# A change to a kernel

A Trainium2 kernel in Tile. Each change is traced through the code before it is run; then its result is given, and at the end why.

## The inputs

From the reference program:

~~~python
D_MODEL = 1024
BATCH = 1
SEQ = 1024
DEPTH = 1
MIX_WIDTH = D_MODEL
HG_WIDTH = MIX_WIDTH // 2
HG_HEAD_DIM = 128
HG_HEADS = HG_WIDTH // HG_HEAD_DIM
GL_WIDTH = MIX_WIDTH - HG_WIDTH
GL_HEADS = 4
GL_DV = GL_WIDTH // GL_HEADS
GL_DK = GL_DV // 2
GL_QK = GL_HEADS * GL_DK
GATE_RANK = 16
GATE_TAU = 16.0
CHUNK = 16
N_GROUPS = 8
EXPERTS_PER_GROUP = 8
N_EXPERTS = N_GROUPS * EXPERTS_PER_GROUP
TOP_K = 2
D_EXPERT = D_MODEL // 2
MOE_BLOCK = 128
DEEPNORM_ALPHA = (2.0 * DEPTH) ** 0.25
DEEPNORM_BETA = (8.0 * DEPTH) ** -0.25
LN_EPS = 1e-5
IN_SPLITS = (HG_WIDTH, HG_WIDTH, HG_WIDTH, HG_WIDTH, GL_QK, GL_QK, GL_WIDTH, GATE_RANK, GL_WIDTH)
IN_COLS = sum(IN_SPLITS)
kernel_name = 'hymba_hgrn2_gla_hmoe_deepnorm'
_drawn_inputs = setup_inputs
def setup_inputs(seed: int = 0) -> dict:
    key = jax.random.key(seed)
    ks = jax.random.split(key, 20)
    L = DEPTH
    f32 = jnp.float32
    def nrm(k, shape, scale):
        return jax.random.normal(k, shape, f32) * scale
    col_scale = jnp.concatenate([jnp.full((n,), DEEPNORM_BETA if i in (2, 6) else 1.0, f32)
                                 for i, n in enumerate(IN_SPLITS)])
    return {
        'x': nrm(ks[0], (BATCH, SEQ, D_MODEL), 1.0),
        'w_in': nrm(ks[1], (L, D_MODEL, IN_COLS), D_MODEL ** -0.5) * col_scale,
        'w_a2': nrm(ks[2], (L, GATE_RANK, GL_QK), GATE_RANK ** -0.5),
        'b_a': nrm(ks[3], (L, GL_QK), 0.1),
        'lb_logits': nrm(ks[4], (L + 1, HG_WIDTH), 0.5),
        'norm_h': 1.0 + nrm(ks[5], (L, HG_WIDTH), 0.02),
        'norm_g': 1.0 + nrm(ks[6], (L, GL_WIDTH), 0.02),
        'w_out': nrm(ks[7], (L, MIX_WIDTH, D_MODEL), MIX_WIDTH ** -0.5 * DEEPNORM_BETA),
        'ln1_g': 1.0 + nrm(ks[8], (L, D_MODEL), 0.02),
        'ln1_b': nrm(ks[9], (L, D_MODEL), 0.02),
        'w_group_router': nrm(ks[10], (L, D_MODEL, N_GROUPS), D_MODEL ** -0.5),
        'w_expert_router': nrm(ks[11], (L, D_MODEL, N_EXPERTS), D_MODEL ** -0.5),
        'w_gate': nrm(ks[12], (L, N_EXPERTS, D_MODEL, D_EXPERT), D_MODEL ** -0.5 * DEEPNORM_BETA),
        'w_up': nrm(ks[13], (L, N_EXPERTS, D_MODEL, D_EXPERT), D_MODEL ** -0.5 * DEEPNORM_BETA),
        'w_down': nrm(ks[14], (L, N_EXPERTS, D_EXPERT, D_MODEL), D_EXPERT ** -0.5 * DEEPNORM_BETA),
        'ln2_g': 1.0 + nrm(ks[15], (L, D_MODEL), 0.02),
        'ln2_b': nrm(ks[16], (L, D_MODEL), 0.02),
    }
def setup_inputs(seed=0):
    import zlib
    import numpy as np
    out = dict(_drawn_inputs(seed))
    spreads = {}
    factors = {'w_a2': 2.684,
     'b_a': 6.441,
     'norm_h': 8.0,
     'norm_g': 8.0,
     'ln1_g': 2.947,
     'ln1_b': 2.803,
     'ln2_g': 2.863,
     'ln2_b': 2.858}
    for name, (base, spread) in spreads.items():
        noise = np.random.default_rng([zlib.crc32(name.encode()), seed]).standard_normal(out[name].shape)
        drawn = base * np.exp(spread * noise) if base else spread * noise
        out[name] = __import__('jax').numpy.asarray(drawn.astype(out[name].dtype))
    for name, factor in factors.items():
        out[name] = (out[name] * factor).astype(out[name].dtype)
    return out
~~~

## The kernel

This version passes the check below. Parts that the changes do not touch are left out, as marked.

~~~python
from contextlib import ExitStack
from types import SimpleNamespace
import numpy as np
import concourse.bass as bass
import concourse.tile as tile
from concourse import mybir
from concourse._compat import with_exitstack
F32 = mybir.dt.float32
F32R = mybir.dt.float32r
BF = mybir.dt.bfloat16
I32 = mybir.dt.int32
AF = mybir.ActivationFunctionType
# ... lines 13 to 16 left out
D = 1024
NT = T // 128
KT = D // 128
# ... lines 20 to 23 left out
GP = 4
NG = NE // (2 * GP)
# ... lines 26 to 42 left out
    c[:, C_SL128:C_SL128 + 128] = p[None, :]
    c[:, C_TOK:C_TOK + 8] = 128 * np.arange(8)[None, :] + p[:, None] + 1
    c[:, C_TOKN:C_TOKN + 8] = c[:, C_TOK:C_TOK + 8] - BIG
    c[:, C_I8:C_I8 + 8] = np.arange(8)[None, :]
    c[:, C_BLK:C_BLK + NOV] = np.arange(NOV)[None, :]
    return c
@with_exitstack
def mixer_moe_kernel(ctx: ExitStack, tc: tile.TileContext, x_in, xT_in, wf_in, wv_in, wvg_in, wa2_in,
                     cols_in, wout_in, ln_in, wr_in, wg_in, wu_in, wd_in, const_in, out):
    nc = tc.nc
    npair = NE // 2
    V, S, G, PE = nc.vector, nc.scalar, nc.gpsimd, nc.tensor
    cpool = ctx.enter_context(tc.tile_pool(name="consts", bufs=1))
    voap = ctx.enter_context(tc.tile_pool(name="voa", bufs=1))
    dram = ctx.enter_context(tc.tile_pool(name="dram", bufs=1, space=bass.MemoryType.DRAM))
    cst = cpool.tile([128, C_MSK], F32, name="cst")
    cols = cpool.tile([128, 66], F32, name="cols")
    ident = cst[:, C_ID:C_ID + 128]
    VO = [voap.tile([128, NT, 4, 128], F32, name="VO0"), None]
    def vo(ts, h):
# ... lines 63 to 68 stand in the diff
        pad = dict(padded_shape=[128, 2 * NT])
        ve = pool.tile([128, n], F32, name=nm + "ve", **pad)
        V.tensor_scalar(ve, var, EPS, None, op0=OP.add)
        y = pool.tile([128, n], F32, name=nm + "y", **pad)
        t = pool.tile([128, n], F32, name=nm + "t", **pad)
        V.tensor_scalar(t.bitcast(I32), ve.bitcast(I32), 1, None, op0=OP.logical_shift_right)
        V.tensor_scalar(y.bitcast(I32), t.bitcast(I32), -1.0, float(0x5F3759DF), op0=OP.mult, op1=OP.add)
        for _ in range(3):
            V.tensor_tensor(t, y, y, OP.mult)
            V.scalar_tensor_tensor(t, t, -0.5, ve, op0=OP.mult, op1=OP.mult)
            V.scalar_tensor_tensor(y, t, 1.5, y, op0=OP.add, op1=OP.mult)
        return y
    def after(a, b, reason, kind=mybir.DependencyClass.Sync):
        tc.add_manual_dep(a.ins, b.ins.name, mybir.DependencyInfo(kind, mybir.DependencyReason.DATA), reason=reason)
    def order(a, b, reason):
        after(a, b, reason, mybir.DependencyClass.NoSync)
    xpool = tc.alloc_tile_pool(name="xT", bufs=1, side="right")
    xh = xpool.tile([128, KT, T], F32R, name="xh")
    xl = xpool.tile([128, KT, T], F32R, name="xl")
# ... lines 88 to 114 left out
    queue, wts, heads = [], {}, []
    done, count, cur, limit = [0], [0], [None], [0]
    def weights(i, parts=2):
        if queue[i][0] is None:
# ... lines 119 to 124 left out
        def part(j):
            ks = slice(j * m, j * m + m)
            raw = wst.tile([128, m, 128], F32, name="wr", bufs=2)
            nc.sync.dma_start(raw, queue[i][0][:, ks])
# ... lines 129 to 131 left out
    def block(i):
        hi, lo = wts.pop(i)
        pieces = queue[i + 1][2](i + 1) if i + 1 < len(queue) else []
        made = 0
        for n in range(2):
            ps = ps_proj.tile([128, 512], F32, name="pp")[:hi.shape[-1]]
            ts = slice(n * 512, (n + 1) * 512)
            for k in range(KT):
                terms = [(hi, xh), (hi, xl)] + ([(lo, xh)] if lo is not None else [])
                for j, (w, x_) in enumerate(terms):
# ... lines 142 to 146 left out
                    if k == KT - 1 and j == len(terms) - 1:
                        queue[i][1](ps, ts)
                    yield
        for _, piece in pieces:
            piece()
    free, whole = set(), []
    def homes_of(g, j):
        if g < 2:
            if j == 0:
                whole[:] = [voap.tile([128, KT, 512], F32R, name="VO1")]
# ... lines 157 to 161 left out
    def v_weights(i):
        g, src = queue[i][3], queue[i][0]
# ... lines 164 to 176 left out
    def v_block(i):
        w = wts.pop(i)
        g = queue[i][3]
        if g == 2:
            VO[1] = voap.tile([128, NT, 4, 128], F32, name="VO1")
        pieces = queue[i + 1][2](i + 1)
        made = 0
        for b in range(NT // 2):
            ps = ps_proj.tile([128, 2, 256], F32, name="pp")
            for half in range(2):
                for t in range(2):
                    ts = slice((2 * b + t) * 128, (2 * b + t + 1) * 128)
                    for k in range(4 * half, 4 * half + 4):
# ... lines 190 to 201 left out
        for _, p_ in pieces:
            p_()
    def step():
        if cur[0] is None:
            if done[0] == limit[0]:
                return False
            cur[0] = (v_block if queue[done[0]][3] is not None else block)(done[0])
        try:
            next(cur[0])
# ... lines 211 to 216 left out
    def fill(n):
        end = count[0] + n
        while count[0] < end and step():
            pass
    def need(i):
        while done[0] <= i and step():
            pass
# ... lines 224 to 248 left out
    def put(name, src, evac):
        at[name] = len(queue)
        queue.append((src, evac, weights, None))
# ... lines 252 to 255 left out
    def put_v(g):
        at[f"v{g}"] = len(queue)
        queue.append(((wv_in[g] if g < 3 else wvg_in)[:, :, 0:256], None, v_weights, g))
# ... lines 259 to 274 left out
    def first_blocks():
# ... lines 276 to 284 left out
        def load_w(E, w, i):
            E.dma_start(raw[w][:, ks(i)], queue[w][0][:, ks(i)])
# ... lines 287 to 307 left out
        nc.sync.dma_start(cols, cols_in)
        nc.sync.dma_start(cst, const_in[:, :C_MSK])
        for i in range(2):
# ... lines 311 to 316 left out
            if i == 0:
                order(c, early_x, "x goes first")
        for i in range(2):
            for q in range(4):
                order(lower(q, i, 2), up, "the upper parts go first")
# ... lines 322 to 324 left out
        banks = [[ps_proj.tile([128, 512], F32, name="pp") for _ in range(2)] for _ in range(2)]
        def products(n, w, k, own, cs=slice(0, 512)):
# ... lines 327 to 331 left out
            else:
                PE.matmul(banks[n][w], hi[:, k], xl[:, k, ts], start=False, stop=(k == KT - 1))
                if k == KT - 1:
                    out_ = queue[w][1](banks[n][w], ts)
                    if n == w == 0:
                        order(out_, cast, "x goes first")
        for c0, c1 in ((0, 128), (128, 256), (256, 512)):
            for k in range(KT)[ks(0)]:
                products(0, 0, k, True, slice(c0, c1))
        for own in (True, False):
            for i in range(2):
                for w in range(own and i == 0, 2):
                    for k in range(KT)[ks(i)]:
                        products(0, w, k, own)
        for w in range(2):
            for own in (True, False):
                for k in range(KT):
                    products(1, w, k, own)
        done[0] = 2
        for _, piece in v_weights(2):
            piece()
    def setup():
        ac = g1.tile([128, 512], F32, name="acc")
        mskf, gar = ac[:, 0:160], ac[:, 256:384].rearrange("p (k n) -> p k n", n=16)
# ... lines 356 to 361 stand in the diff
        V.tensor_tensor(sm, cols[:, 0:4], cols[:, 4:8], OP.max)
        V.tensor_tensor(e0, cols[:, 0:4], sm, OP.subtract)
        V.tensor_tensor(e1, cols[:, 4:8], sm, OP.subtract)
        S.activation(e0, e0, AF.Exp)
        S.activation(e1, e1, AF.Exp)
        V.tensor_tensor(e1, e0, e1, OP.add)
        V.reciprocal(e1, e1)
        V.tensor_tensor(lb, e0, e1, OP.mult)
        V.tensor_scalar(oml, lb, -1.0, 1.0, op0=OP.mult, op1=OP.add)
        V.tensor_copy(mski, mskf)
        V.tensor_copy(msk0, mskf[:, 0:32])
        for t_ in Ab:
            G.memset(t_, 0.0)
        G.memset(ones, 1.0)
        S.copy(gahl[:, :, 0:16], gar)
        V.tensor_tensor(gahl[:, :, 16:32], gar, gahl[:, :, 0:16], OP.subtract)
    ready = {}
    carried = []
    def prepare(u):
        k, q = kq[u]
        lg = g1.tile([128, T], F32, name="lg")
        P = g1.tile([128, T], F32, name="P")
        ready[u] = q, k, lg, P
        if u < 4:
            V.tensor_scalar(k, k, oml[:, u:u + 1], lb[:, u:u + 1], op0=OP.mult, op1=OP.add)
            S.activation(lg, k, AF.Ln)
            yield
            V.tensor_scalar(k, k, -1.0, 1.0, op0=OP.mult, op1=OP.add)
        else:
            p = u - 4
            ba = cols[:, 8 + p:9 + p]
            e = g2.tile([128, T], F32, name="d")
            for n in range(4):
                ts = slice(n * 256, (n + 1) * 256)
                zp_ = bank()[:, 0:256]
                r = slice(32 * n, 32 * n + 32)
                PE.matmul(zp_, wa2[r, p * 128:(p + 1) * 128], gaT[r], start=True, stop=True)
                S.activation(e[:, ts], zp_, AF.Abs, bias=ba)
                V.tensor_scalar(lg[:, ts], zp_, ba, 0.0, op0=OP.add, op1=OP.min)
                if n % 2:
                    yield
            S.activation(e, e, AF.Exp, scale=-1.0)
            S.activation(e, e, AF.Ln, bias=1.0)
            G.tensor_tensor(lg, lg, e, OP.subtract)
        yield
        for c in range(NT):
            cs = slice(c * 128, (c + 1) * 128)
            V.tensor_tensor_scan(P[:, cs], ones, lg[:, cs], 0.0, OP.mult, OP.add)
            if c % 2:
                yield
    def second(a, li):
        return a.rearrange("p c (n two h) -> p c n two h", two=2, h=1 << li)[:, :, :, 1] if li else a
    def gla(u):
# ... lines 415 to 422 left out
        def masked(sps, li):
            for hh in range(nh):
                if li == 0:
                    V.tensor_tensor(acc[:, hh], sps[hh], msk0[:, None, :].to_broadcast([128, NT, 32]), OP.mult)
                else:
                    m = second(mski[:, None, 32 * li:32 * li + 32], li)
                    V.copy_predicated(second(acc[:, hh], li), m.to_broadcast([128, NT, 16 >> li, 1 << li]),
# ... lines 430 to 433 left out
        def level(li):
# ... lines 435 to 449 left out
            else:
# ... lines 451 to 454 left out
                V.tensor_tensor(b4(e), b4(P), Pv[:, :, 0, h - 1:h].to_broadcast([128, nb, 2 * h]), OP.subtract)
# ... lines 456 to 460 left out
        def scores(li):
            Kt, Qt = kqs.pop(li)
            if li < 5:
# ... lines 464 to 471 left out
                if li == 4:
                    for hh in range(nh):
                        for j in range(4):
                            d_ = slice(32 * j, 32 * j + 32)
                            (G.tensor_copy if hh == 0 else S.copy)(A[hh][d_, :, d_], acc[d_, hh])
# ... lines 477 to 507 left out
        def decayed_q():
# ... lines 509 to 511 left out
            order(V.tensor_copy(gdec, QI.rearrange("p (c i) -> p c i", i=128)[:, :, 127]), made[6], "scores go first")
            order(V.tensor_tensor(QI, q, QI, OP.mult), made[6], "scores go first")
        def decayed_k():
            d = dd["k"] = g1.tile([128, T], F32, name="lg")
            dd["KLt"] = g1.tile([128, NT, 128], F32, name="KLt")
            V.tensor_tensor(d.rearrange("p (c i) -> p c i", i=128), Pc, Pc[:, :, 127:128].to_broadcast([128, NT, 128]),
                            OP.subtract)
            decay = S.activation(d, d, AF.Exp, scale=-sc)
            if h0 == 0:
                order(decay, heads[-1], "the next weights go first")
            order(V.tensor_tensor(d, k, d, OP.mult), made[4], "scores go first")
        def turn_k(half):
            tp = bank4()
            for i in range(4):
                c = half * 4 + i
                PE.transpose(tp[:, i], dd["k"][:, c * 128:(c + 1) * 128], ident)
            S.copy(dd["KLt"][:, half * 4:half * 4 + 4], tp)
        def states():
            ups = [bank4() for _ in range(2)]
# ... lines 531 to 541 left out
        def outputs(half):
            if not osb:
                osb.extend(g2.tile([128, NT, 128], F32, name="osb") for _ in range(nh))
                ssq.append(small.tile([128, 2, NT], F32, name="ssq")[:, :nh])
            ops = [bank4() for _ in range(nh)]
            for i in range(4):
                c = 4 * half + i
                for hh in range(nh):
                    if c:
                        PE.matmul(ops[hh][:, i], dd["QI"][rows[hh], c * 128:(c + 1) * 128], St[rows[hh], c - 1],
                                  start=(i == (half == 0)), stop=False)
            for i in range(4):
                c = 4 * half + i
                for hh in range(nh):
                    PE.matmul(ops[hh][:, i], A[hh][:, c], vo(c, h0 + hh), start=False, stop=(i == 3))
            for hh in range(nh):
                for i in range(4):
                    junk = small.tile([128, 128], BF, name="junk")
                    c = 4 * half + i
                    S.activation(junk, ops[hh][:, i], AF.Square, accum_out=ssq[0][:, hh, c:c + 1])
                V.tensor_copy(osb[hh][:, 4 * half:4 * half + 4], ops[hh])
        def norm():
# ... lines 564 to 566 left out
            for hh in range(nh):
                V.tensor_tensor(osb[hh], osb[hh], rs[:, hh, :, None].to_broadcast([128, NT, 128]), OP.mult)
        def turn_o(hh):
            gain = cols[:, 10 + h0 + hh:11 + h0 + hh]
            for half in range(2):
                tp = bank4()
                for i in range(4):
                    PE.transpose(tp[:, i], osb[hh][:, half * 4 + i], ident)
                V.tensor_scalar(vo(slice(half * 4, half * 4 + 4), h0 + hh), tp, gain, None, op0=OP.mult)
        return SimpleNamespace(level=level, scores=scores, decayed_q=decayed_q, decayed_k=decayed_k, turn_k=turn_k,
                               states=states, outputs=outputs, norm=norm, turn_o=turn_o, nh=nh, v=f"v{h0 // 2}")
    def mixer():
        limit[0] = at["g6"]
        for i in range(12):
            PE.matmul(zp, zt[:, 0:128], zt, start=True, stop=True)
        first_blocks()
        setup()
        for _ in prepare(0):
            pass
        old, un = None, gla(0)
        for li in range(3):
            un.level(li)
# ... lines 589 to 595 stand in the diff
            un.level(3)
            un.level(4)
            un.decayed_k()
            fill(18 if two else 26)
            un.scores(1)
            un.level(5)
            if two:
                fill(18)
            un.scores(2)
            un.level(6)
            un.decayed_q()
            free.add(u)
            fill(18 if two else 26)
            if old:
                old.turn_o(0)
            un.scores(3)
            if two:
                fill(18)
                if old.nh == 2:
                    old.turn_o(1)
                for half in range(2):
                    un.turn_k(half)
            un.scores(4)
            fill(18 if two else 26)
            if not two:
                for half in range(2):
                    un.turn_k(half)
            un.scores(5)
            un.scores(6)
# ... lines 625 to 652 stand in the diff
    tb = ctx.enter_context(tc.tile_pool(name="tables", bufs=1, reuse_waits="tile"))
    rank = tb.tile([128, NT, 2], F32, name="rank")
    gatev = tb.tile([128, NT, 2], F32, name="gatev")
    oh12 = tb.tile([128, 2, NT, NE], BF, name="oh12")
    oh1, oh2 = oh12[:, 0], oh12[:, 1]
    msum = tb.tile([128, NE], F32, name="msum")
    trib = tb.tile([128, 128], BF, name="trib")
    oneb = tb.tile([128, 128], BF, name="oneb")
    V.tensor_copy(trib, cst[:, C_TRI:C_TRI + 128])
    V.memset(oneb, 1.0)
    V.memset(msum, 0.0)
    first_slot = lambda n: cst[0:n, C_I8:C_I8 + 8, None].to_broadcast([n, 8, 8])
    V.tensor_copy(msum[0:1].rearrange("p (g e) -> p g e", g=8), first_slot(1))
    gidx = tb.tile([128, 2 * NG], I32, name="gidx")
    rtok = tb.tile([128, 2 * NG], F32, name="rtok")
    sidx = tb.tile([128, 2], I32, name="sidx")
    places = tb.tile([128, NE // 2], F32, name="places")
    place = tb.tile([128, 128], BF, name="place")
    by_place = cst[:, C_SL128:C_SL128 + 128].rearrange("p (k j h q) -> p h k q j", k=2, j=4, h=2)
# ... lines 672 to 678 left out
    def load_wout(k, raws, bufs=None):
        for c in range(0, D, 512):
# ... lines 681 to 685 left out
    W1N, W2N = 4, 4
    w2p = ctx.enter_context(tc.tile_pool(name="w2", bufs=W2N, reuse_waits="tile"))
    for k in range(0, KT, 2):
        wt = w2p.tile([128, 2, 2, D], F32R, name="w2u")
# ... lines 690 to 692 left out
    def split(t, half):
        ot = VO[half][:, t].rearrange("p h d -> p (h d)")
# ... lines 695 to 697 left out
        G.tensor_tensor(ol, ot, oh, OP.subtract)
        return oh, ol
    with tc.tile_pool(name="wor", bufs=4, reuse_waits="tile") as wor:
# ... lines 701 to 703 left out
    fill(1000)
    psA.close()
    wst.release()
    xpool.release()
    rp = b1.enter_context(tc.tile_pool(name="rp", bufs=2, reuse_waits="tile"))
    sp2 = b1.enter_context(tc.tile_pool(name="sp2", bufs=2, reuse_waits="tile"))
    wr = rp.tile([128, KT, 72], F32, name="wr", bufs=1)
    S.dma_start(wr, wr_in)
    w1p = ctx.enter_context(tc.tile_pool(name="w1", bufs=W1N, side="right", reuse_waits="tile"))
    preR = tc.alloc_tile_pool(name="preR", bufs=1, side="right", reuse_waits="tile")
    rows = preR.tile([128, 4, 2, 512], F32, name="w3u")
    rt = [rows[:, t] for t in range(4)]
    rt += [VO[0][:, 2 * t:2 * t + 2].rearrange("p a h d -> p a (h d)") for t in range(4)]
    units = []
    for e in range(0, NE, 2):
        units += [(w_, e + (b ^ (e // 2 % 2))) for w_ in (wg_in, wu_in, wd_in) for b in range(2)]
    NU = 6 * npair
    utile = {}
    def load_unit(i):
        if i >= NU:
# ... lines 724 to 735 stand in the diff
            pend.append((t, sv))
            return None
        cuts = (0, 1, 2, 3) if i == NU - 1 else (0, 4, 6, KT) if i == NU - 3 else (0, 2, 4) if src is wd_in else (0, 4, KT)
        both = pend[-1], (t, sv)
        for a_, b_ in zip(cuts, cuts[1:]):
            for t_, s_ in both:
                d = nc.sync.dma_start(t_[:, a_:b_], s_[:, a_:b_])
        for n in range(2) if i == NU - 1 else ():
            for t_, s_ in both:
                ns = slice(n * 512, (n + 1) * 512)
# ... lines 746 to 753 stand in the diff
    ps_h = psB.enter_context(tc.tile_pool(name="ps_h", bufs=4, space=PSUM))
    ps_xt = psB.enter_context(tc.tile_pool(name="ps_xt", bufs=2, space=PSUM))
    ps_l = psB.enter_context(tc.tile_pool(name="ps_l", bufs=1, space=PSUM))
    ps_t = psB.enter_context(tc.tile_pool(name="ps_t", bufs=1, space=PSUM))
    tabp = ps_t.tile([128, NE], F32, name="tabp")
    def router(t):
        lt = lgt.pop(t)
        el = lt[:, 8:72].rearrange("p (g e) -> p g e", g=8)
        tl = lambda n, w, d=F32: sp2.tile([128, w], d, name=n)
        gm, gi = tl("gm", 8), tl("gi", 8, mybir.dt.uint32)
        V.max(gm, lt[:, 0:8])
        V.max_index(gi, gm, lt[:, 0:8])
        og = tl("og", 8)
        V.tensor_tensor(og, cst[:, C_I8:C_I8 + 8], gi[:, 0:1].to_broadcast([128, 8]), OP.not_equal)
        sel = sp2.tile([128, 8, 8], F32, name="sel")
        V.scalar_tensor_tensor(sel, og[:, :, None].to_broadcast([128, 8, 8]), -3e38, el, op0=OP.mult, op1=OP.add)
        sl = sel.rearrange("p g e -> p (g e)")
        em, ei = tl("em", 8), tl("ei", 8, mybir.dt.uint32)
        V.max(em, sl)
        V.max_index(ei, em, sl)
        rtop[t] = V.tensor_tensor(oh12[:, :, t], expert[:, None, :].to_broadcast([128, 2, NE]),
                                  ei[:, 0:2, None].to_broadcast([128, 2, NE]), OP.is_equal)
# ... lines 776 to 779 left out
        count = lambda: V.tensor_tensor(msum, msum, m, OP.add)
        fin = tl("fin", 1)
        order(V.tensor_tensor(fin, ei[:, 1:2], ei[:, 0:1], OP.is_gt), mop, "the ranks' product goes first")
# ... lines 783 to 786 left out
        def gates(behind=None):
# ... lines 788 to 799 left out
            if behind:
                for o in ops:
                    order(o, behind, "the rows that are to be fetched go first")
# ... lines 803 to 806 left out
    def ranks(t, E=V):
# ... lines 808 to 813 left out
        wide = lambda a: a[:, :, None, None].to_broadcast([128, 2, 2, 32])
# ... lines 815 to 825 left out
        V.tensor_tensor(so, slots[:, None, :].to_broadcast([128, 2, CAP]),
                        rank[:, t, :, None].to_broadcast([128, 2, CAP]), OP.is_equal)
# ... lines 828 to 845 left out
    def w_out(t, half, ohl, behind=None):
        oh, ol = ohl
        hpt[t] = [ps_h.tile([128, 512], F32, name="hp") for _ in range(2)]
        for part, n in [(i, n) for i in range(2) for n in range(2)] if behind else [(None, 0), (None, 1)]:
            hp = hpt[t][n]
            ns = slice(n * 512, (n + 1) * 512)
            for i in range(4) if part is None else (2 * part, 2 * part + 1):
                k = 4 * half + i
# ... lines 854 to 857 left out
                if behind and i == 1 - n:
                    order(end, behind, "the router of the tile before goes first")
# ... lines 860 to 863 left out
    def norm1(t):
# ... lines 865 to 869 left out
        first = t % 2 == 0 and t < NT - 2
        if first:
            mvs[t + 1] = sp2.tile([128, 2, 2], F32, name="mv", bufs=2)
        mv2 = mvs[t + 1] if first else mvs.pop(t) if t < NT - 2 else sp2.tile([128, 1, 2], F32, name="mv1", bufs=2)
        V.bn_aggr(mv2[:, 0 if first else mv2.shape[1] - 1], st.rearrange("p a b -> p (a b)"))
        if first:
# ... lines 876 to 880 left out
        V.tensor_scalar(ve, var, EPS, None, op0=OP.add)
        V.tensor_scalar(g.bitcast(I32), ve.bitcast(I32), 1, None, op0=OP.logical_shift_right)
        V.tensor_scalar(hv, var, EPS, -0.5, op0=OP.add, op1=OP.mult)
        V.tensor_scalar(nrs.bitcast(I32), g.bitcast(I32), -1.0, float(0x5F3759DF - 2 ** 31), op0=OP.mult, op1=OP.add)
        for _ in range(3):
# ... lines 886 to 895 left out
    def scaled_rows(t):
        r = rt[t]
        rs, nm, _ = stats[t]
# ... lines 899 to 901 left out
    def logits(t):
        r = rt[t]
        tps = []
        for half in range(2):
            tp = ps_xt.tile([128, 4, 128], F32, name="xtp")
            for i in range(4):
                PE.transpose(tp[:, i], r[:, half, i * 128:(i + 1) * 128], ident)
            tps.append(tp)
        lp = (ps_h.tile([128, 512], F32, name="hp") if t > NT - 3 else ps_l.tile([128, 72], F32, name="lp"))[:, :72]
        for half in range(2):
            xt = rp.tile([128, 4, 128], F32, name="xt", bufs=2)
            S.copy(xt, tps[half])
            for i in range(4):
                c = half * 4 + i
                end = PE.matmul(lp, xt[:, i], wrg[:, c], start=(c == 0), stop=(c == KT - 1))
        rs, nm, _ = stats[t]
# ... lines 918 to 920 left out
        else:
            G.tensor_tensor(lg, csb[:, 0], nm.to_broadcast([128, 72]), OP.mult)
            G.tensor_tensor(lg, lg, csb[:, 1], OP.add)
        V.scalar_tensor_tensor(lg, lp, rs, lg, op0=OP.mult, op1=OP.add)
# ... lines 925 to 927 left out
    xa, xb = [rp.tile([128, 4, 128], F32, name="xt", bufs=2).rearrange("p a b -> p (a b)") for _ in range(2)]
    lnc = cols[:, 18:34].rearrange("p (a k) -> p a k", a=2)
    wrb = [x_[:, 0:288].rearrange("p (k n) -> p k n", n=72) for x_ in (xa, xb)]
    for i, w_ in enumerate(wrb):
        ks = slice(4 * i, 4 * i + 4)
        V.tensor_tensor(w_, wr[:, ks], lnc[:, 1, ks, None].to_broadcast([128, 4, 72]), OP.mult)
# ... lines 934 to 936 left out
    V.tensor_tensor(wrg, wr, lnc[:, 0, :, None].to_broadcast([128, KT, 72]), OP.mult)
# ... lines 938 to 954 left out
    for i in range(2):
        after(load_unit(i), ld, "the first rows of x go before weights that are needed later")
    for t in range(NT):
# ... lines 958 to 960 left out
        if t == 2:
            load_unit(2)
        if t == 4:
            load_unit(3)
# ... lines 965 to 973 left out
    for i in (6, 7):
        load_unit(i)
    stored = set()
    for t in range(NT):
        last = t == NT - 1
        second = split(t, 1)
        if last:
            load_unit(10)
# ... lines 982 to 999 left out
        if t == 4:
            load_unit(4)
    for i in (8, 9):
        load_unit(i)
# ... lines 1004 to 1006 left out
    rows_of = {(0, 0): xgs[0], (0, 1): xgs[1], (1, 0): xgs[2]}
    ln1, ln2 = [], []
    gates = router(t)
    for i, o in enumerate(ranks(t - 1, G)):
        order(o, newton[-6 + 2 * i], "between the steps of the last tile's norm")
        order(newton[-5 + 2 * i], o, "between the steps of the last tile's norm")
# ... lines 1013 to 1018 left out
    first = V.tensor_scalar(sidx, tokf[:, 0:2], -1.0, None, op0=OP.add)
    gates(first)
    so, rhs = rst[t]
    V.tensor_tensor(rhs[:, :, :, 1], oh12[:, :, t].rearrange("p j (a b) -> p j b a", b=2),
                    gatev[:, t, :, None, None].to_broadcast([128, 2, 2, 32]), OP.mult)
    gt = ps_l.tile([128, 72], F32, name="lp")[:, 0:32]
    table_part(1, gt)
    order(V.tensor_copy(gcol, tabp[:, 32:64]), first, "the rows that are to be fetched go first")
    tabs = V.tensor_tensor(gcol, gcol, gt, OP.add)
    own = tb.tile([128, NE // 2], F32, name="own")
    order(V.tensor_tensor(own, noff, tokf, OP.add), tabs, "the tables go first")
    fin = tb.tile([128, NE // 2], BF, name="fin")
    V.tensor_scalar(fin, own, BIG, None, op0=OP.is_lt)
    infront = tb.tile([128, NE // 2], BF, name="infront")
    quads = lambda a_: a_.rearrange("p (g q) -> p g q", q=GP)
# ... lines 1034 to 1036 left out
    V.tensor_copy(rtok.rearrange("p (g c) -> p g c", c=2)[:, :, 1], quads(own)[:, :, GP - 1])
    V.tensor_scalar(gidx.rearrange("p (g c) -> p g c", c=2)[:, :, 1], quads(own)[:, :, GP - 1], -1.0, None, op0=OP.add)
# ... lines 1039 to 1042 left out
    ps_c = mp.enter_context(tc.tile_pool(name="ps_c", bufs=4, space=PSUM))
    ps_x = mp.enter_context(tc.tile_pool(name="ps_x", bufs=2, space=PSUM))
    m1 = ctx.enter_context(tc.tile_pool(name="m1", bufs=1, reuse_waits="tile"))
    for xg in (xgs[2], xgs[0]):
        G.memset(xg, 0.0)
    mw = ctx.enter_context(tc.tile_pool(name="mw", bufs=2, reuse_waits="tile"))
    preL = tc.alloc_tile_pool(name="preL", bufs=1, reuse_waits="tile")
    def gather(dst, idx):
        return G.indirect_dma_start(out=dst, out_offset=None, in_=x1d,
                             in_offset=bass.IndirectOffsetOnAxis(ap=idx, axis=0),
                             bounds_check=T - 1, oob_is_err=False)
    def scatter(dst, idx, src, rows):
        return G.indirect_dma_start(out=dst, out_offset=bass.IndirectOffsetOnAxis(ap=idx, axis=0),
                             in_=src, in_offset=None, bounds_check=rows - 1, oob_is_err=False)
    def turned(products, halves, dst=None):
        xt = (xts if dst is None else dst).rearrange("p (c s) -> p c s", c=KT)
        for half in halves:
            tp = ps_x.tile([128, 4, 128], F32, name="tp")
            for i in range(4):
                products(tp[:, i], half * 4 + i)
            for i in range(4):
                c = half * 4 + i
                S.activation(xt[:, c], tp[:, i], AF.Identity, bias=cols[:, 42 + c:43 + c], scale=cols[:, 34 + c:35 + c])
        return xt
    def transposed(src, dst=None):
        sv = src.rearrange("p (k c) -> p c k", c=KT)
        return turned(lambda o, c: PE.transpose(o, sv[:, c], ident), (0, 1), dst)
# ... lines 1070 to 1079 left out
    def hidden(sg, ahead=()):
        hp = ps_x.tile([128, 4, 128], F32, name="tp")
        sv = sg.rearrange("p (k c) -> p c k", c=4)
        for c in range(4):
            PE.transpose(hp[:, c], sv[:, c], ident)
        hT = mw.tile([128, 4, 128], F32, name="hT", bufs=1)
        turn = ends["turn"] = V.tensor_copy(hT, hp)
        for o in ahead:
            order(o, turn, "the hidden rows go first")
        return hT
    def hidden_halves(sg):
        sv = sg.rearrange("p (k c) -> p c k", c=4)
        hT = mw.tile([128, 4, 128], F32, name="hT", bufs=1)
        for half, copy in enumerate((V.tensor_copy, S.copy)):
            cs = slice(2 * half, 2 * half + 2)
            hp = ps_x.tile([128, 2, 128], F32, name="tp")
            for i in range(2):
                PE.transpose(hp[:, i], sv[:, 2 * half + i], ident)
# ... lines 1098 to 1103 left out
    def norm2(o, stats_of, w, root=None):
# ... lines 1105 to 1118 left out
        for _ in range(1 if root else 3):
# ... lines 1120 to 1123 left out
        return V.scalar_tensor_tensor(o, o, rs, w[1], op0=OP.mult, op1=OP.add)
# ... lines 1125 to 1138 left out
    def gained(E, o):
        first = E.tensor_tensor(o, o, ln1[0], OP.mult)
        E.tensor_tensor(o, o, ln1[1], OP.add)
        return first
    def spread_in(col, w=None):
        n = col.shape[-1]
        w = mw.tile([128, n, 128], F32, name="sg", bufs=1) if w is None else w.rearrange("p (a b) -> p a b", a=n)
        V.tensor_tensor(w, ident[:, None, :].to_broadcast([128, n, 128]), col[:, :, None].to_broadcast([128, n, 128]),
                        OP.mult)
        return w
    def spread_out(w, name, pool):
        n = w.shape[1]
        tp = ps_x.tile([128, n, 128], F32, name="tp")
        PE.matmul(tp.rearrange("p a b -> p (a b)"), one1.to_broadcast([128, 128]), w.rearrange("p a b -> p (a b)"),
# ... lines 1153 to 1156 left out
    def slot_tokens(g):
        return spread_out(spread_in(tokf[:, GP * g:GP * g + GP]), "trow", mw)
# ... lines 1159 to 1163 left out
        V.scalar_tensor_tensor(places, tp, 1.0, fin, op0=OP.add, op1=OP.mult)
    def first_rows(g):
        for _ in first_rows_of(g):
            pass
    def first_rows_of(g):
        tp = ps_x.tile([128, 1], F32, name="tp")
        for q in range(GP - 1):
            col = slice(GP * g + q, GP * g + q + 1)
# ... lines 1172 to 1175 left out
            PE.matmul(tp, m, tokf[:, col], start=(q == 0), stop=(q == GP - 2))
# ... lines 1177 to 1180 left out
    def classes(p):
        return (0, 1) if p % GP < GP - 1 else (1,)
    def fetch_rows(g, cs=(0, 1)):
        return [gather(rows_of[g % 2, c], gidx[:, 2 * g + c:2 * g + c + 1]) for c in cs][0]
    def split_rows(g, c, E, rest=None, behind=None):
        x = rows_of[g % 2, c].rearrange("p (k c) -> p c k", c=KT)
# ... lines 1187 to 1190 left out
        if behind:
            order(cast, behind, "the gate goes first")
        first = E.tensor_tensor(rest, x, b0, OP.subtract)
        second = S.copy(b1, rest)
        ends[g] = E.tensor_tensor(b2, rest, b1, OP.subtract)
        return first, second, ends[g]
    def pickers(p):
        g, ms = p // GP, []
        for c in classes(p):
            m = mw.tile([128, 128], BF, name="pick", bufs=4)
            V.tensor_scalar(m, trow[0][:, p % GP], rtok[:, 2 * g + c:2 * g + c + 1], None, op0=OP.is_equal)
            ms += [(parts[:, c, i], m) for i in range(3)]
        return ms
    def adders(p):
        m = ring.tile([128, 2, 128], F32R, name="adds", bufs=1)
        V.tensor_scalar(m, grow[0], tokf[:, p:p + 1], None, op0=OP.is_equal)
        return m
    def add_rows(p, m):
        g, q = divmod(p, GP)
        if q == 0:
            sums[g] = [[ps_c.tile([128, 512], F32, name="cp") for _ in range(2)] for _ in range(2)]
        for c in classes(p):
            for n in range(2):
# ... lines 1214 to 1220 stand in the diff
        if g == NG - 1 and c:
            for n in range(2):
                V.bn_stats(st[:, n], cps[n])
            norm2(xg, st, ln2, cps)
        else:
            for n in range(2):
                ns = slice(n * 512, (n + 1) * 512)
                V.scalar_tensor_tensor(xg[:, ns], xg[:, ns], ALPHA, cps[n], op0=OP.mult, op1=OP.add)
                V.bn_stats(st[:, n], xg[:, ns])
            norm2(xg, st, ln2)
        outs.append(scatter(out, gidx[:, 2 * g + c:2 * g + c + 1], xg, T))
        return outs[-1]
    ys, outs, sums, ends, trow, grow = {}, [], {}, {}, [], []
    first = gather(xgs[2], sidx[:, 0:1])
    G.memset(one1, 1.0)
    G.memset(xgs[1], 0.0)
# ... lines 1237 to 1248 stand in the diff
                      utile[6 * p + 4 + b][:, c, n * 512:(n + 1) * 512], start=(c == 0), stop=(c == 3))
    def pairs():
        nonlocal ring, home, parts, evacuated
        last = npair - 1
        def rows_by(p, u, dst, xt, between={}):
            for c in range(KT):
                for b in range(2):
                    PE.matmul(dst[64 * b:64 * b + 64], xt[:, c, 64 * b:64 * b + 64], utile[6 * p + u + b][:, c],
                              start=(c == 0), stop=(c == KT - 1))
                if c in between:
                    between[c]()
            for b in range(2):
                load_after(6 * p + u + b)
        def gate(p, gp):
            sg = mw.tile([128, FF], F32, name="sg", bufs=1)
            return sg, S.activation(sg, gp, AF.Silu)
        def all_scaled(p, yps):
            ys[p] = ring.tile([128, 2, D], F32R, name="y")
            return [scaled(yps, n, gcol[:, p:p + 1], ys[p][:, 0], ys[p][:, 1]) for n in range(2)][-1]
        def next_rows(g):
            for c in range(2):
                order(gained(G, rows_of[g % 2, c]), ends[g], "the next group's rows go first")
# ... lines 1271 to 1280 left out
        sg, _ = gate(0, gp)
# ... lines 1282 to 1285 left out
        rows_by(0, 2, up, xt, {4: lambda: next(firsts)})
        next(firsts, None)
# ... lines 1288 to 1292 left out
        def turns():
            next(firsts)
            hT.append(hidden(sg))
            next(firsts, None)
            order(ends["turn"], ends["own"], "the first rows' numbers go first")
        rows_by(1, 0, gp, xt1, {4: turns})
        hT = hT[0]
        wslot = spread_in(tokf[:, 0:GP], xts[:, 0:512])
        wrow = spread_in(rtok[:, 0:2], xts[:, 512:768])
        sg, _ = gate(1, gp)
        yps = [ps_c.tile([128, 512], F32, name="cp") for _ in range(2)]
# ... lines 1304 to 1306 left out
        preL.release()
        preR.release()
        home = ctx.enter_context(tc.tile_pool(name="home", bufs=1, side="right", reuse_waits="tile"))
        parts = home.tile([128, 2, 3, KT, 128], BF, name="parts")
        ring = ctx.enter_context(tc.tile_pool(name="ring", bufs=1, reuse_waits="tile"))
        rows_of[1, 1] = ring.tile([128, D], F32, name="rows")
        evacuated = all_scaled(0, yps)
        low = split_rows(0, 0, V, rows_of[1, 1])
        order(low[0], evacuated, "the sums of the pair before go first")
        order(split_rows(0, 1, G)[1], low[1], "the tile whose rest is there first goes first")
        up = ps_g.tile([128, FF], F32, name="gu")
        rows_by(1, 2, up, xt1)
        V.tensor_tensor(sg, sg, up, OP.mult)
        trow[:] = [spread_out(wslot, "trow", mw)]
        hT = hidden(sg, [low[2]])
        picks = pickers(2)
        yps = [ps_g.tile([128, 512], F32, name="gu") for _ in range(2)]
        for n in range(2):
            for c in range(4):
                down(1, yps, hT, n, c)
        grow[:] = [spread_out(wrow, "grow", ring)]
        adds = adders(0)
        picked(picks, (0,))
        add_rows(0, adds)
        last_rows = fetch_rows(1, (1,))
        order(fetch_rows(1, (0,)), last_rows, "the rows that are known first go first")
# ... lines 1333 to 1340 stand in the diff
                next_rows(g)
            if p > 2 and q > 1 and g + 1 < NG:
                split_rows(g + 1, q - 2, G)
            if p < last:
                picks = pickers(p + 1)
            if p == last:
                gp = ps_x.tile([128, FF], F32, name="tp")
                add_rows(p - 1, adds)
                own = [mw.tile([128, 128], F32, name="own") for _ in range(2)]
                V.tensor_scalar(own[0], grow[0][:, 1], tokf[:, p:p + 1], None, op0=OP.is_equal)
                V.tensor_scalar(own[1], ident, ALPHA, None, op0=OP.mult)
                for n in range(2):
                    PE.matmul(sums[g][1][n], own[1], rows_of[g % 2, 1][:, n * 512:(n + 1) * 512], start=False, stop=False)
            else:
                gp = ps_g.tile([128, FF], F32, name="gu")
            up = ps_g.tile([128, FF], F32, name="gu")
            rows_by(p, 0, gp, xt)
# ... lines 1358 to 1365 stand in the diff
                order(G.drain(), outs[-1], "the rows that are complete go first")
            rows_by(p, 2, up, xt)
            V.tensor_tensor(sg, sg, up, OP.mult)
            if p < last:
                picked(picks, (0,))
# ... lines 1371 to 1376 stand in the diff
            for n in range(2) if p < last - 1 else ():
                for c in range(4):
                    down(p, yps, hT, n, c)
                if n == 0:
                    xt = picked(picks, (1,))
                    if q == 2 and g + 1 < NG:
                        trow[:] = [slot_tokens(g + 1)]
                scaled(yps, n, gcol[:, p:p + 1], ys[p][:, 0], ys[p][:, 1])
            if p > last - 2:
                if p < last:
                    xt = picked(picks, (1,))
                for c in range(4):
                    for n in range(2):
                        down(p, yps, hT, n, c)
                if p < last:
                    for n in range(2):
                        scaled(yps, n, gcol[:, p:p + 1], ys[p][:, 0], ys[p][:, 1])
            if q == 0:
                grow[:] = [row_tokens(g)]
# ... lines 1396 to 1399 left out
            for b in range(2):
                load_after(6 * p + 4 + b)
            if p == npair // 2:
                count_check()
        y = ring.tile([128, 2, D], F32, name="y")[:, 0]
        S.mul(y[:, 0:512], yps[0], gcol[:, last:last + 1])
        V.tensor_scalar(y[:, 512:D], yps[1], gcol[:, last:last + 1], None, op0=OP.mult)
        for n in range(2):
            PE.matmul(sums[NG - 1][1][n], own[0], y[:, n * 512:(n + 1) * 512], start=False, stop=True)
        finish_rows(NG - 1, 1)
    ring = home = parts = evacuated = None
    with tc.manual_schedule(engines={mybir.EngineType.PE}):
        pairs()
    def block_tables():
# ... lines 1414 to 1425 left out
        V.tensor_scalar(nb, cnt, 0.0, None, op0=OP.is_gt)
# ... lines 1427 to 1435 left out
        for q in range(NOV // 16):
            cm = xts.rearrange("p (a b) -> p a b", b=NE)
            V.tensor_tensor(cm, inc[:, None, :].to_broadcast([128, 16, NE]),
                            blk[:, 16 * q:16 * q + 16, None].to_broadcast([128, 16, NE]), OP.is_le)
# ... lines 1440 to 1442 left out
        V.tensor_scalar(odd, oexp, 1, 1, op0=OP.logical_shift_right, op1=OP.bitwise_and)
# ... lines 1444 to 1453 left out
        V.tensor_scalar(fl, rk, float(OVB), None, op0=OP.is_ge)
# ... lines 1455 to 1457 left out
        for j, oh in enumerate((oh1, oh2)):
            pr = mw.tile([128, NT, NE], F32, name="sg", bufs=1)
            V.tensor_tensor(pr, oh, st_[:, None, :].to_broadcast([128, NT, NE]), OP.mult)
# ... lines 1461 to 1481 left out
    def block(i):
        ei = nc.values_load(oexp[0:1, bass.ds(i, 1)], engines=(mybir.EngineType.SP,), min_val=0, max_val=NE - 1,
                            skip_runtime_bounds_check_because="counts of compares with 63 experts' ends")
# ... lines 1485 to 1500 left out
        wt = w2p.tile([128, 4, D], F32, name="w2u")
# ... lines 1502 to 1510 left out
    def block_sums():
        for t in range(NT):
# ... lines 1513 to 1517 left out
            gained(V, z)
# ... lines 1519 to 1525 left out
            for o in outs:
                after(d, o, "the general path's rows go over the others")
    nfl = nc.values_load(over[0:1, 0:1], min_val=0, max_val=1, skip_runtime_bounds_check_because="a maximum of compares")
    with tc.For_i(0, nfl):
# ... lines 1530 to 1532 left out
        nblk = nc.values_load(onum[0:1, 0:1], min_val=0, max_val=NOV,
                              skip_runtime_bounds_check_because="2048 assignments in blocks of 128 and 64 experts")
# ... lines 1535 to 1571 left out
def kernel(**inputs):
# ... lines 1573 to 1581 left out
    args.append(nc.dram_tensor("out_0_dram", (T, D), F32, kind="ExternalOutput").ap())
# ... lines 1583 to 1585 left out
    return np.asarray(r.results[0]["out_0_dram"]).reshape(1, T, D)
~~~

## The check

Each version is built for the chip and then run in the instruction-level simulator with its race detector on. The run must end, and the outputs must be finite and agree with the reference within bounds. A version can fail by a data race, a semaphore race, a deadlock, NaN or inf, wrong values, a read of memory that it has not written, or a refusal by the build. The simulator fills memory that was never written with NaN and refuses most reads of bytes that still belong to an earlier tile. Tile gives a tile its slot at its first write; tiles of one tag take their slots in the order in which the code first writes them, while other ready work may be reordered; a deadlock over slots is found when the kernel is built.

## Change 1, to the kernel above

~~~diff
--- before.py
+++ after.py
@@ -63,6 +63,7 @@
         return VO[h // 4][:, ts, h % 4]
     x1d = dram.tile([T, D], F32, name="x1d")
     yd = dram.tile([2 * T, D], F32, name="yd")
+    lnd = dram.tile([4, D], F32, name="lnd")
     lb = cpool.tile([128, 4], F32, name="lb")
     oml = cpool.tile([128, 4], F32, name="oml")
     def rstd_of(pool, var, n, nm):
@@ -356,6 +357,8 @@
         nc.sync.dma_start(mskf, const_in[:, C_MSK:])
         nc.sync.dma_start(gar, wvg_in[:, :, 256:272])
         nc.sync.dma_start(wa2, wa2_in)
+        for j in range(4):
+            nc.sync.dma_start(lnd[j].rearrange("(q c) -> q c", c=8), cols_in[:, 34 + 8 * j:42 + 8 * j])
         sm = small.tile([128, 4], F32, name="sm", bufs=1)
         e0 = small.tile([128, 4], F32, name="e0", bufs=1)
         e1 = small.tile([128, 4], F32, name="e1", bufs=1)
@@ -589,7 +592,11 @@
         fill(76)
         for u in range(6):
             two = un.nh == 2
-            fill(12)
+            if old:
+                for half in range(2):
+                    old.outputs(half)
+            else:
+                fill(12)
             un.scores(0)
             if old:
                 old.norm()
@@ -625,28 +632,23 @@
             need(at[un.v])
             fill(26 if not two else 14 if u < 5 else 12)
             un.states()
-            steps = iter(())
+            old = un
             if u < 5:
                 need(at[f"q{u + 1}"])
-                steps = prepare(u + 1)
-            next(steps, None)
-            fill(34 if u < 5 else 20)
-            next(steps, None)
-            un.outputs(0)
-            for _ in steps:
-                pass
-            old = un
-            if u < 5:
+                for _ in prepare(u + 1):
+                    pass
                 un = gla(u + 1)
                 for li in range(3):
                     un.level(li)
-            fill(34 if u < 5 else 20)
-            old.outputs(1)
+            fill(80 if u < 5 else 40)
+        for half in range(2):
+            old.outputs(half)
         old.norm()
         fill(34)
+        limit[0] = len(queue)
+        fill(20)
         for hh in range(2):
             old.turn_o(hh)
-        limit[0] = len(queue)
     with tc.manual_schedule(engines={mybir.EngineType.PE}):
         mixer()
         gl.close()
@@ -724,12 +726,16 @@
             return None
         src, e = units[i]
         shape = [128, 4, D] if src is wd_in else [128, KT, FF]
-        r = i if i < 4 else (i - 2) if i < 10 else (i - 3) % (W1N + W2N)
-        pool, name = ((preR if i == 4 else preL, "w3u") if i in (4, 5) else (voap, "VO1") if i == 10 else
+        r = i if i < 4 else (i - 2) if i < 10 else (i - 3 - (i > 19)) % (W1N + W2N)
+        pool, name = ((preR if i == 4 else preL, "w3u") if i in (4, 5) else (voap, "VO1") if i in (10, 19) else
                       (w1p, "w1u") if r < W1N else (w2p, "w2u"))
         t = pool.tile(shape, F32, name=name)
         sv = src[e].rearrange("(p c) n -> p c n", c=4 if src is wd_in else KT)
         utile[i] = t
+        if i in (8, 9):
+            for c in range(0, KT, 2):
+                d = nc.sync.dma_start(t[:, c:c + 2], sv[:, c:c + 2])
+            return d
         if i < NU - NSPL:
             return nc.sync.dma_start(t, sv)
         if i % 2 == 0:
@@ -746,8 +752,8 @@
                 d = nc.sync.dma_start(t_[:, 3, ns], s_[:, 3, ns])
         return d
     def load_after(i):
-        if i not in (4, 5, 10):
-            load_unit(i + W1N + W2N + (3 if i < 4 else 1 if i < 10 else 0))
+        if i not in (4, 5, 19):
+            load_unit(i + W1N + W2N + (3 if i < 4 else 1 if i < 19 else 0))
     pend = []
     NSPL = 12
     psB = ExitStack()
@@ -1214,7 +1220,8 @@
                 for i in range(2):
                     PE.matmul(sums[g][c][n], m[:, c], ys[p][:, i, n * 512:(n + 1) * 512], start=(q == 0 and i == 0),
                               stop=(q == GP - 2 + c and i == 1))
-        return finish_rows(g, q - GP + 2) if q > GP - 3 else None
+        if g and q > GP - 3:
+            finish_rows(g, q - GP + 2)
     def finish_rows(g, c):
         xg, cps = rows_of[g % 2, c], sums[g][c]
         st = mw.tile([128, 2, 6], F32, name="st")
@@ -1237,12 +1244,12 @@
     after(load_unit(5), first, "the rows of the first pair go before weights that are needed later")
     def load_vectors():
         lns = voap.tile([128, 4, D], F32, name="VO1")
-        for j in range(4):
-            nc.sync.dma_start(lns[0:1, j].rearrange("o (q c) -> o q c", c=8), cols_in[None, :, 34 + 8 * j:42 + 8 * j])
+        nc.sync.dma_start(lns[0:128:32], lnd[None].to_broadcast([4, 4, D]))
         ln1.extend(lns[:, j] for j in range(2))
         ln2.extend(lns[:, j] for j in range(2, 4))
+    def spread_vectors():
         for w in ln1 + ln2:
-            G.partition_broadcast(w, w[0:1])
+            V.stream_shuffle(w, w, [0] * 32)
     def down(p, yps, hT, n, c):
         for b in range(2):
             PE.matmul(yps[n][64 * b:64 * b + 64], hT[:, c, 64 * b:64 * b + 64],
@@ -1333,8 +1340,8 @@
         evacuated = all_scaled(1, yps)
         xt = picked(picks, (1,))
         adds = adders(1)
-        load_after(11)
-        load_vectors()
+        for u in (10, 11):
+            load_after(u)
         for p in range(2, npair):
             g, q = divmod(p, GP)
             if q == 1:
@@ -1358,8 +1365,12 @@
             sg, silu = gate(p, gp)
             if p == 2:
                 split_rows(1, 0, G, behind=silu)
+            if p == 3:
+                load_vectors()
+            if p == 4:
+                spread_vectors()
                 for c in range(2):
-                    order(gained(V, rows_of[0, c]), evacuated, "the sums of the pair before go first")
+                    gained(G, rows_of[0, c])
             if p == last:
                 order(S.activation(mw.tile([128, 1], F32, name="zve"), one1, AF.Sqrt), silu, "one table, then the other")
             if p == last - 1:
@@ -1371,6 +1382,9 @@
             hT = (hidden if p < last - 1 else hidden_halves)(sg)
             if p < last:
                 add_rows(p - 1, adds)
+            if p == 4:
+                for c in range(2):
+                    finish_rows(0, c)
             yps = [ps_g.tile([128, 512], F32, name="gu") for _ in range(2)]
             if p < last:
                 ys[p] = ring.tile([128, 2, D], F32R, name="y")
~~~

### Trace

1. The hunks in order.
- a. New DRAM tile `lnd` [4, D] F32.
- b. `setup`: four sync DMAs `cols_in[:, 34+8j:42+8j]` to `lnd[j]`, DRAM to DRAM.
- c. `mixer`: `old.outputs(half)` moves to the head of the next trip, before `scores(0)`; it takes `osb`, `ssq` and `bank4()` tiles.
- d. Loop tail: `prepare(u+1)` runs whole; the last `outputs` follow the loop; `limit[0] = len(queue)` and `fill(20)` come before `turn_o`.
- e. `load_unit`: ring index `r` shifts above 19; unit 19 takes tag `VO1`; units 8 and 9 load in four pieces.
- f. `load_after`: skips 4, 5, 19; offset 11 for i < 4, 9 for i = 6..18.
- g. `add_rows`: no `finish_rows` for g = 0.
- h. `load_vectors`: one DMA into `lns[0:128:32]`; `spread_vectors` uses `V.stream_shuffle` in place.
- i. `load_after(10)` and `load_after(11)` before the loop.
- j. `load_vectors` at p = 3; `spread_vectors` and `gained(G, rows_of[0, c])` at p = 4.
- k. `finish_rows(0, c)` at p = 4.

2. Hunks e, f, i: is every unit loaded once? W1N + W2N = 8, NU = 6 × 32 = 192. i = 0..3 load 11..14. i = 6..18 load 15..27, with 10 loading 19. i = 19 loads nothing. i = 20 loads 28, and i = 183 loads 191. Units 11 to 191 each appear once.

3. Do the pools match? Units 11..14 have r = 0..3, freed by units 0..3 in `w1p`. Units 15..18 have r = 4..7, freed by 6..9 in `w2p`. Unit 19 follows unit 10 in `VO1`. Unit 20 has r = (20−4) % 8 = 0 and follows unit 11 (r = 0). Unit 27 has r = 7 and follows 18 (r = 7). Unit 28 has r = 0 and follows 20. Each load comes after the last read of the tile whose slot it takes. Units 8 and 9: `units[8]` is index 2 of pair 1, so `wu_in`, shape [128, KT, FF], and `t[:, c:c+2]` for c = 0, 2, 4, 6 covers k = 0..7.

4. The tag `VO1` (bufs = 1): order unit 10, unit 19, `lns`. Unit 10 is read by `down(1, ...)` before `load_after(10)`. Unit 19 = 6×3 + 1 is read by `rows_by(3, 0, gp, xt)`, which precedes `if p == 3: load_vectors()`. So for this slot `lns` waits for matmuls issued earlier. `lns` is 4 × 1024 × 4 = 16 KiB, as are the units. No cycle over this slot.

5. Hunk b: `lnd[j]` viewed as [128, 8] matches the source slice [128, 8]. Element q×8 + c is the same order the removed DMA gave `lns[0:1, j]`. The read in `load_vectors` goes through the pool tile `lnd`, so Tile puts the wait on these four DMAs.

6. Hunk h, the DMA. `lns[0:128:32]` has shape [4, 4, D]: partitions 0, 32, 64, 96. The step is on dim 0; the Trainium skill, "DMA: Bandwidth & Descriptors", names trouble for partition steps in later dims and allows a repeating source. Whether a step of 32 on dim 0 is taken by a DMA, the Trainium skill does not say. After this DMA, four partitions of `lns` are written: 4 × 16 KiB of 128 × 16 KiB.

7. Hunk h, the shuffle. `V.stream_shuffle(w, w, [0] * 32)` with `w = lns[:, j]`, shape [128, 1024]. Who has written the input under the name `lns`? The slot is fresh for `lns` at the DMA, and the DMA writes four partitions. Partitions 1..31, 33..63, 65..95 and 97..127 hold unit 19's weights. The removed line read `w[0:1]` only, exactly the written partition. The new input operand names all 128 partitions. The mask picks lane 0 of each 32, so the values that come out would be right: partition 32n holds the vector. But the access pattern covers 124 partitions with bytes of the earlier tile, and the simulator refuses a read of such bytes. No memset of `lns` stands between `load_vectors` and `spread_vectors`. Whether the check counts only the lanes the mask selects is not printed. On the printed operand, the read at j = 0, p = 4 covers unit 19's bytes. This suspicion stays open.

8. Hunks g, j, k: `ln1` and `ln2` readers. The passing code called `finish_rows(0, 0)` at p = 3 and `finish_rows(0, 1)` at p = 4. Now both are at p = 4, after `spread_vectors` and `gained`. `next_rows(g)` first runs at q = 1, p = 5, later than the spread. `gained` moves to GpSimd with SBUF operands only, which is legal. Tile orders the shuffle, `gained` and the `xg` update through the tiles.

9. PSUM tag `cp`, 4 slots. `sums[0]` takes all four at `add_rows(0)`. `add_rows(3)` runs at p = 4 and closes c = 1 with `stop=(q == GP - 2 + c and i == 1)`. `finish_rows(0, c)` then reads all four. `sums[1]` is first written by `add_rows(4)` at p = 5, after those reads. `classes(3)` is `(1,)`, so nothing writes c = 0 after its stop at q = 2. The slots free in time.

10. Rows of group 0: when is `rows_of[0, c]` refilled for group 2? The passing code scattered c = 1 at p = 4 in the same place, so a fetch for c = 1 comes later. The call that fetches c = 0 is in lines left out. `split_rows(0, ...)` read the rows before the loop, ahead of `gained`. `add_rows` now returns None; both printed calls ignore the result.

11. Hunks c, d. `outputs` of unit u now follows `gla(u+1)` and levels 0..2, and precedes `un.scores(0)`. The second half already stood after those levels in the passing code, so `QI`, `St` and `A` of the old unit lived that long before. `decayed_q` and `states` of the new unit come later than both halves. `old.norm()` follows both halves, so `ssq` columns 0..7 are written. For u = 5, both halves run after the loop, then `norm`. `fill(20)` with the raised limit starts queue entries from `g6` before `turn_o`; what those evacuate is in lines left out.

12. Weighing. The weight ring, the `VO1` order and the `cp` slots close, so a deadlock is not expected. The values would be right if the shuffle ran. A build refusal of the strided DMA or the in-place shuffle is possible but rests on nothing printed. The read in step 7 happens on every schedule: an input of 128 partitions of which the tile wrote four. The forecast is a refused read of another tile's bytes at the first `stream_shuffle`, with a pass as the alternative if only selected lanes count.

Verdict before the run: it reads memory that it has not written, or goes out of bounds (chance of passing: 35 in 100).

### Result

The version read memory that it had not written, or went out of bounds.

~~~text
RuntimeError: Attempt to read data for sbuf tensor VO1_7235 (id: 702) accessed memory that's potentially conflicting with
  - VO1_7064 (line 732, id: 681)
~~~

## Why change 1 failed

Another version passed the same check. Against the failing version:

~~~diff
--- before.py
+++ after.py
@@ -1244,6 +1244,7 @@
     after(load_unit(5), first, "the rows of the first pair go before weights that are needed later")
     def load_vectors():
         lns = voap.tile([128, 4, D], F32, name="VO1")
+        G.memset(lns, 0.0)
         nc.sync.dma_start(lns[0:128:32], lnd[None].to_broadcast([4, 4, D]))
         ln1.extend(lns[:, j] for j in range(2))
         ln2.extend(lns[:, j] for j in range(2, 4))
~~~

The message reports a read of a `VO1` tile over bytes still owned by an earlier `VO1` tile. Under that tag the mixer's tiles come first; after them the code shown writes unit 10, unit 19, then `lns`, in one slot. `nc.sync.dma_start(lns[0:128:32], ...)` writes partitions 0, 32, 64 and 96. `V.stream_shuffle(w, w, [0] * 32)` names `lns[:, j]`, all 128 partitions, as input, so 124 still hold the earlier tile's bytes. The message gives no instruction, but by the diff's line numbers its line 732 is `t = pool.tile(shape, F32, name=name)` in `load_unit`, so the earlier tile is a weight unit, likely unit 19. The other printed uses of `lns` follow the shuffles, which write all 128 partitions, so the reader is a shuffle, likely the first at `p == 4`.

The rule is the simulator's, as the check states it: most reads of bytes that still belong to an earlier tile are refused. The result suggests that the whole input operand counts, not only the lanes the mask selects. The passing kernel was protected because `G.partition_broadcast(w, w[0:1])` read only the written partition and wrote all 128.

`G.memset(lns, 0.0)` writes every byte under `lns` before the DMA, so the operand is owned. If the mask picks lane 0 of each 32 partitions, the zeros never reach a result, and the line satisfies the check without altering values. Whether a chip would be harmed depends on the mask's meaning, which neither the code nor the Trainium skill spells out; not run.

The trace in hindsight. Step 7 decided it: "the access pattern covers 124 partitions with bytes of the earlier tile". No step that bears on the verdict is found false; step 10 miscounts, since three calls of `add_rows` are printed, not two, and all three ignore the result. Its doubt over whether only selected lanes count is settled against them, as far as the message pins the reader. Its remark that the values "would be right" rested on a guess at the mask; the repaired version's simulator pass supports it. That pass also settles step 6 (the build takes the step of 32 on dim 0), the in-place shuffle in step 12, and the slot orders of steps 2 to 4 and 9. Steps 10 and 11 rested on left-out lines, and the passing version keeps those changes.

To carry over. When a broadcast that reads one written partition is replaced by an in-place shuffle over a freshly allocated tile, compare the partitions that the input operand names with those written under that tile's name; the mask does not narrow what the simulator checks.
